# A change to a kernel

A Trainium2 kernel in raw Bass. Each change is traced through the code before it is run; then its result is given, and at the end why.

## The inputs

From the reference program:

~~~python
D_MODEL = 1024
BATCH = 1
SEQ = 256
DEPTH = 2
CTX_LEN = 256
GRID_W = 64
W_FOURIER = D_MODEL // 2
N_FOURIER_GROUPS = 4
W_SSM = D_MODEL // 2
SSM_GROUP = 16
N_SSM_GROUPS = W_SSM // SSM_GROUP
SSM_STATE = 64
DT_MIN = 1e-3
DT_MAX = 1e-1
D_FF = ((8 * D_MODEL // 3 + 255) // 256) * 256
N_EXPERTS = 8
TOP_K = 2
D_FF_EXPERT = 7 * D_MODEL // 2
N_DENSE = (DEPTH + 1) // 2
N_MOE = DEPTH // 2
OFF_SSM = W_FOURIER
OFF_GA = W_FOURIER + W_SSM
OFF_GB = OFF_GA + D_MODEL
IN_COLS = OFF_GB + D_MODEL
EPS = 1e-6
POS_BASE = 10000.0
kernel_name = 'fourier_s5_gated_moe_diffusion_block'
~~~

The reference program's inputs, by name, type and shape:

~~~text
x: float32 [1, 256, 1024]
c: float32 [1, 1024]
ctx: float32 [1, 256, 1024]
c_ctx: float32 [1024]
w_mod: float32 [2, 1024, 6144]
b_mod: float32 [2, 6144]
norm1_g: float32 [2, 1024]
norm2_g: float32 [2, 1024]
w_in: float32 [2, 1024, 3072]
w_four: float32 [2, 512, 1024]
ssm_a_re: float32 [2, 2, 32, 64]
ssm_a_im: float32 [2, 2, 32, 64]
ssm_log_dt: float32 [2, 2, 32]
ssm_b_re: float32 [2, 2, 32, 64, 16]
ssm_b_im: float32 [2, 2, 32, 64, 16]
ssm_c_re: float32 [2, 2, 32, 16, 64]
ssm_c_im: float32 [2, 2, 32, 16, 64]
ssm_d: float32 [2, 512]
w_glu_a: float32 [2, 512, 1024]
w_glu_b: float32 [2, 512, 1024]
w_out: float32 [2, 1024, 1024]
ffn_w_gate: float32 [1, 1024, 2816]
ffn_w_up: float32 [1, 1024, 2816]
ffn_w_down: float32 [1, 2816, 1024]
moe_w_router: float32 [1, 1024, 8]
moe_b_router: float32 [1, 8]
moe_w_gate: float32 [1, 8, 1024, 3584]
moe_w_up: float32 [1, 8, 1024, 3584]
moe_w_down: float32 [1, 8, 3584, 1024]
final_g: float32 [1024]
~~~

## The kernel

This version passes the check below. Parts that the changes do not touch are left out, as marked.

~~~python
from contextlib import ExitStack
import numpy as np
import concourse.bass as bass
from concourse import mybir
F32 = mybir.dt.float32
F32R = mybir.dt.float32r
I32 = mybir.dt.int32
U32 = mybir.dt.uint32
ALU = mybir.AluOpType
ACT = mybir.ActivationFunctionType
AX = mybir.AxisListType
P = 128
D = 1024
KD = D // P
CTX = 256
SEQ = 256
NT = CTX + SEQ
# ... lines 18 to 20 left out
CHUNK = 8
NCH = NT // CHUNK
ST = 64
SG = 16
FF = 2816
FB = FF // P
PARTS = (12, 10)
# ... lines 28 to 31 left out
RING = 3
MRING = 3
SLOT = 4096
# ... lines 35 to 38 left out
MOD_BATCH = (4, 8, 12, ADA_TILES)
FFN_MOD = 12
MOD_TILE = (0, 1, 2, 3, 4, 5, 7, 10, 11, 12, 13, 14)
MOD_BEHIND = (1, 2, 3, 4, 5, 6, 7, 10, 12, 13, 14, 15)
PAIR_TILE = (2, 4, 6, 11, 13, 15)
# ... lines 44 to 50 stand in the diff
C_FIRST = 282
C_TRI, C_IOTA, C_CS, C_CN, C_SN = 282, 410, 666, 922, 1434
# ... lines 53 to 83 left out
def program(nc, a, out, bps, cks, gds, uds, yds):
    top = ExitStack()
    with top:
        def sem(name):
            return top.enter_context(nc.semaphore(name))
        def sb(stack, name, shape, dt=F32):
            return stack.enter_context(nc.sbuf_tensor(name, shape, dt))
        ps = top.enter_context(nc.psum_tensor("ps", [P, 8, 512], F32))
        con = sb(top, "con", [P, C_N])
        hT = sb(top, "hT", [P, KD, NT])
# ... lines 94 to 99 left out
        pick = sb(top, "pick", [P, 15])
# ... lines 101 to 108 left out
        ones = con[:, C_ONE:C_ONE + P]
# ... lines 110 to 118 left out
        landed = [sem(f"landed{i}") for i in range(RING)]
# ... lines 120 to 123 left out
        mod_rows_done = sem("mod_rows_done")
# ... lines 125 to 128 left out
        bbar_ready = sem("bbar_ready")
        powers_made = sem("powers_made")
# ... lines 131 to 137 stand in the diff
        u_stored = sem("u_stored")
        pack_in = sem("pack_in")
# ... lines 140 to 142 left out
        sq_ready = sem("sq_ready")
# ... lines 144 to 147 left out
        a_copied = sem("a_copied")
        mixed_high = sem("mixed_high")
# ... lines 150 to 155 stand in the diff
        dense_done = sem("dense_done")
        side_done = sem("side_done")
        bank_free = [sem(f"bank_free{i}") for i in range(8)]
        scan_step = sem("scan_step")
        mix_ready = sem("mix_ready")
# ... lines 161 to 165 left out
        def dense(keys, banks):
            for n, key in enumerate(keys):
                b = banks[n % len(banks)]
                bank_of[key] = (b, uses[b])
                uses[b] += 1
                dense_order.append(key)
        def side(keys, banks=(4, 5, 6, 7)):
            for n, key in enumerate(keys):
# ... lines 174 to 176 left out
                if key[0] == "lag":
                    lag_at[key] = ITS * key[1] + 4 * key[2] + 3
                else:
                    side_order.append(key)
        def blocks_of(l, names):
# ... lines 182 to 188 stand in the diff
             + [("dft2", 0, m, s) for m in range(4) for s in range(2)], (5, 6, 7))
        side([("lag", 0, mh) for mh in range(2)], (4,))
        side([("turn", 1, n, r) for n in range(3) for r in range(2)])
# ... lines 192 to 197 stand in the diff
                ffn_keys += [("gate", 0, m), ("up", 0, m)]
            ffn_keys += [("down" + str(part), 0, m) for m in range(8)]
        dense(ffn_keys[:4], (4, 5, 6, 7))
        dense(ffn_keys[4:], (0, 1, 4, 5))
        dense([("ss", 1, 0), ("inv", 1, 0)], (6, 7))
# ... lines 203 to 207 left out
        dense(blocks_of(1, ("out",)), range(8))
# ... lines 209 to 214 stand in the diff
                return ps[:, b, :], dense_done, bank_free[b], dense_at[key], n
            if key in lag_at:
                return ps[:, b, :], lags_done, bank_free[b], lag_at[key], n
            return ps[:, b, :], side_done, bank_free[b], side_at[key], n
        def bank_for(pe, key):
            bank, _, free, _, n = place(key)
            if n:
                pe.wait_ge(free, n)
            return bank
# ... lines 224 to 227 left out
        def taken(eng, key):
            _, _, free, _, n = place(key)
            eng.wait_ge(free, n + 1)
# ... lines 231 to 235 left out
        def reads_stored(l, n, b):
            return 16 * (sum(READ_BUF[l][i] == b for i in range(n + 1)) + (l and READ_BUF[0].count(b)))
        split_tiles = ffn_tiles + [("w_in", 1, 1), ("w_in", 1, 0)]
        out_tiles = [("w_out", 1, 0), ("w_out", 1, 1)]
# ... lines 240 to 246 left out
        for i, key in enumerate(ffn_tiles):
# ... lines 248 to 254 left out
        stream_at = {k: i for i, k in enumerate(stream)}
        slot_at, use_at, before_at = [], [], []
        first = stream_at[ffn_tiles[0]]
        for i, key in enumerate(stream):
            if i < first:
                slot = i % RING
            elif key[0] == "mod":
                slot = (first + 2) % RING
            elif key in ffn_tiles[0:15]:
                slot = (first + ffn_tiles.index(key) % 2) % RING
            else:
                n_ = i - stream_at[ffn_tiles[15]]
                slot = (first + (1, 0, 2)[(n_ - (n_ > 0)) % 3]) % RING
# ... lines 268 to 305 left out
        aTl = sb(lows, "aTl", [P, KD, NT], F32R)
        ringl = [sb(lows, f"ringl{i}", [P, SLOT], F32R) for i in range(RING)]
        lows.close()
        early = ExitStack()
        aT = sb(early, "aT", [P, KD, NT])
        ring = [sb(early, f"ring{i}", [P, SLOT]) for i in range(RING)]
# ... lines 312 to 331 left out
        mixed_low = ExitStack()
        Gl = sb(mixed_low, "Gl", [P, KD, NT], F32R)
        mixed_low.close()
        G = sb(mix, "G", [P, KD, NT])
        pack = sb(mix, "pack", [P, MB, NT])
# ... lines 337 to 342 stand in the diff
        Q = R3.rearrange("p (a m c) -> p a m c", a=4, m=4)
        par = ExitStack()
# ... lines 345 to 348 left out
        par.close()
        uF = sb(mix, "uF", [P, MB, NT])
        prep = ExitStack()
        BPh = [sb(prep, f"BPh{i}", [P, 2, 4, P]) for i in range(NBP - 1)]
        prep.close()
# ... lines 354 to 359 stand in the diff
        H = sb(mix, "H", [P, NCH + 1, 2, 32])
        sc1 = sb(mix, "sc1", [P, 2, 32])
        sc2 = sb(mix, "sc2", [P, 2, 32])
        work = ExitStack()
# ... lines 364 to 369 stand in the diff
        mix.close()
        BPs = [BP0] + BPh
        pack4 = pack[:].rearrange("p m (g c) -> p m g c", g=8)
        sg = sb(mid, "sg", [P, 2, NT])
# ... lines 374 to 385 stand in the diff
        moe = ExitStack()
# ... lines 387 to 406 left out
        S = sb(moe, "S", [P, 2, 2 * P], F32R)
# ... lines 408 to 458 left out
        for i_ in range(NE // 2):
# ... lines 460 to 487 left out
        def _(sp):
            sp.dma_start(silu_c[:], a["cT"]).then_inc(cond_in, 16)
            sp.dma_start(con[:, 0:C_FIRST], a["con"][:, 0:C_FIRST]).then_inc(con_in, 16)
            def ring_load(key):
# ... lines 492 to 495 left out
                if n == RING:
                    for i, key_ in enumerate((("mod", 0, 3), ("w_in", 0, 1))):
                        sp.dma_start(GR[:, SLOT * i:SLOT * i + SLOT], tile_src(key_)).then_inc(ahead_in[i], 16)
# ... lines 499 to 502 left out
                if key[0] == "bp":
# ... lines 504 to 510 stand in the diff
                    if before[0] == "mod" and before[2] >= FFN_MOD:
                        sp.wait_ge(mod_step, 2 * KD * (before[2] - FFN_MOD + 1))
                    elif before[0] == "mod":
                        sp.wait_ge(mod_rows_done, before[2] + 1)
# ... lines 515 to 518 left out
                sp.dma_start(ring[slot_at[n]][:, 0:src.shape[-1]], src).then_inc(landed[slot_at[n]], 16)
# ... lines 520 to 534 left out
            def ys_move(l, mh):
# ... lines 536 to 540 left out
                for j in range(CHUNK):
                    sp.dma_start(dv.rearrange("m (g p) (j c) -> j p (m g) c", p=SG, j=CHUNK)[j],
                                 yv[SG * j:SG * j + SG]).then_inc(y_stored[mh], 16)
                sp.wait_ge(y_stored[mh], 16 * CHUNK * (l + 1))
                sp.dma_start(pack[:, 2 * mh:2 * mh + 2, 0:CHUNK * n], dv.rearrange("m p c -> p m c")).then_inc(ys_in, 16)
# ... lines 546 to 591 left out
        def _(act):
# ... lines 593 to 616 left out
            def masked(l, n):
                c0 = 8 * (n // 2) + 4 * (n % 2)
                act.wait_ge(bbar_ready, l + 1)
                if n == 0:
                    for r in range(2):
                        _, done, _, at, _ = place(("turn", l, ITS - 1, r))
                        act.wait_ge(done, at + 1)
                if l == 1 and n == 0:
                    for b in range(2):
                        act.wait_ge(bw_stored[b], 16 * len(TURNED[b]))
                for c in range(2):
                    nc.scalar.activation(LBs[n][:].rearrange("p g r (c h) -> p c r g h", c=2)[:, c],
                                         raw[:, 0, :, c0:c0 + 4, :], ACT.Copy,
                                         scale=con[:, C_MC + c:C_MC + c + 1]).then_inc(b_masked, 1)
            def turned(l, n):
                mh, q = n // 4, n % 4
                b = 0 if n in TURNED[0] else 1
                BW = (BWs, BW1)[b]
                if l == 1 and TURNED[b].index(n):
                    act.wait_ge(bw_stored[b], 16 * TURNED[b].index(n))
                for r in range(2):
                    bank, free = arrived(act, ("turn", l, n, r))
                    dst = GR[:, SLOT * mh + D * q:SLOT * mh + D * q + D] if l == 0 else BW[:].rearrange("p g r c -> p (g r c)")
                    nc.scalar.activation(dst.rearrange("p (g r c) -> p r g c", g=4, r=2)[:, r],
                                         bank.rearrange("p (g c) -> p g c", g=4), ACT.Copy).then_inc(free, 1)
# ... lines 642 to 646 left out
            def store_reads(l, n):
                b = READ_BUF[l][n]
                o = 0 if n % 2 == 0 else SG
                act.wait_ge(c_made, ITS * l + n + 1)
                act.dma_start(cks[2 * l + n // 4][:, D * (n % 4):D * (n % 4) + D].rearrange("p (a c) -> p a c", a=8),
                              CWs[b][:].rearrange("p r g c -> p (r g) c")[:, :, o:o + P]).then_inc(cw_stored[b], 16)
            def store_lags(l, mh):
                act.wait_ge(g_made, 2 * l + mh + 1)
                act.dma_start(gds[l, 2 * mh:2 * mh + 2].rearrange("m p c -> p m c"), Gs[:]).then_inc(g_stored, 16)
            def stage_u(l, m):
# ... lines 657 to 663 stand in the diff
                                     bank.rearrange("p (c j) -> p j c", j=CHUNK), ACT.Copy).then_inc(free, 1)
                taken(act, key)
                act.dma_start(uds[l, m], stage[:, m, :]).then_inc(u_stored, 16)
            def stage_y(l, mh):
                n = NCH - HALF_C * l
                for c in range(2):
                    bank, free = arrived(act, ("Y", l, mh, c))
                    if mh == 0 and c == 0 and l == 0:
                        for b in range(4):
                            act.wait_ge(cw_stored[b], reads_stored(0, ITS - 1, b))
# ... lines 674 to 676 left out
                    dst = stage[:].rearrange("p m t -> p (m t)")[:, 16 * n * mh:16 * n * mh + 16 * n]
# ... lines 678 to 687 left out
            def evac(key, dst, func=ACT.Copy, cols=NT):
                bank, free = arrived(act, key)
                nc.scalar.activation(dst, bank[:, 0:cols], func).then_inc(free, 1)
            def weights_high(i):
# ... lines 692 to 694 left out
                n_ = stream_at[split_tiles[i]]
                act.wait_ge(landed[slot_at[n_]], 16 * use_at[n_])
                w_ = tile_src(split_tiles[i]).shape[-1]
                nc.scalar.activation(FWH[i % 2][:, 0:w_], ring[slot_at[n_]][:, 0:w_], ACT.Copy).then_inc(w_high, 1)
            def out_weights_high(i):
# ... lines 700 to 708 stand in the diff
                for kk in range(KD):
                    act.wait_ge(a_block, KD * (2 * l + n_) + kk + 1)
                    for s_ in range(lo // CTX, 2):
                        v = slice(256 * s_, 256 * s_ + 256)
                        last = nc.scalar.activation((aTh if split else aT)[:, kk, v], aT[:, kk, v], ACT.Identity,
# ... lines 714 to 720 left out
            for l in range(DEPTH):
                t0 = CTX * l
# ... lines 723 to 773 left out
                for m in range(8):
                    if l == 0 and m == 3:
                        for b in (2, 3):
                            act.wait_ge(cw_stored[b], reads_stored(0, ITS - 1, b))
# ... lines 778 to 780 left out
                    if l == 0 and m == 0:
                        act.wait_ge(c_made, ITS)
                        act.wait_ge(b_masked, 2 * ITS)
# ... lines 784 to 793 left out
                if l == 0:
                    for i in range(3, ITS):
# ... lines 796 to 816 stand in the diff
                        act.wait_ge(mix_ready, 8 + m + 1)
                        nc.scalar.activation(Gh[:, m, :], G[:, m, CTX:NT], ACT.Copy).then_inc(mixed_high, 1)
                    taken(act, ("glua", 1, 7))
# ... lines 820 to 822 left out
                if l == 0:
                    ahead = 2
                    for part, size in enumerate(PARTS):
                        m0 = part * PARTS[0]
# ... lines 827 to 845 left out
            for n_, g in enumerate((0, 2, 1, 3)):
                act.wait_ge(ftok_done, n_ + 1)
                nc.scalar.activation(ftokh[:, g // 2, (g % 2) * 512:(g % 2) * 512 + 512], ps[:, FTOK_BANK[g], :],
                                     ACT.Copy).then_inc(ftok_high, 1)
# ... lines 850 to 922 left out
        def _(dve):
# ... lines 924 to 1085 left out
            def out_powers(l, n):
                d, b = n % 2, READ_BUF[l][n]
                back = 2 + 2 * (l == 0)
                c0 = 8 * (n // 2) + 4 * d
                if n == 0:
                    if l == 0:
                        dve.wait_ge(u_stored, 16 * 4)
                    else:
                        for mh in range(2):
                            dve.wait_ge(y_stored[mh], 16 * CHUNK)
                if n >= back:
                    dve.wait_ge(lags_done, ITS * l + n - back + 1)
                    dve.wait_ge(cw_stored[b], reads_stored(l, n - back, b))
                v = CWs[b][:].rearrange("p r g (k h) -> p r g k h", h=SG)
                q0 = 0 if d else CHUNK
                V.tensor_copy(v[:, 0, :, q0, :], raw[:, 1, 0, c0:c0 + 4, :])
                V.tensor_scalar(v[:, 1, :, q0, :], raw[:, 1, 1, c0:c0 + 4, :], -1.0, None, ALU.mult)
                qs = slice(1, CHUNK + 1) if d else slice(0, CHUNK)
                ks = list(range(1, CHUNK + 1)) if d else list(range(CHUNK, 0, -1))
                spread(l, n, 1, [v[:, r, :, qs, :] for r in range(2)], ks).then_inc(c_made, 1)
                dve.wait_ge(c_made, ITS * l + n + 1)
            def lag_rows(l, mh):
                key = ("lag", l, mh)
                if 2 * l + mh:
                    dve.wait_ge(g_stored, 16 * (2 * l + mh))
                bank, free = arrived(dve, key)
                V.tensor_copy(Gs[:].rearrange("p m c -> p (m c)"), bank[:, 0:2 * GW]).then_inc(free, 1)
                taken(dve, key)
                o = SG * (CHUNK - 1)
                for m in range(2):
                    last = V.scalar_tensor_tensor(Gs[:, m, o:o + SG], con[:, C_E16:C_E16 + SG],
                                                  dskip[:, l, 2 * mh + m:2 * mh + m + 1], Gs[:, m, o:o + SG],
                                                  ALU.mult, ALU.add)
                last.then_inc(g_made, 1)
            def mod_columns(n_):
                lo, hi = (MOD_BATCH[n_ - 1] if n_ else 0), MOD_BATCH[n_]
# ... lines 1122 to 1127 left out
            def mod_add(i, blocks):
                if i not in MOD_TILE:
                    return
                t = FFN_MOD + MOD_TILE.index(i)
                n = stream_at[("mod", 0, t)]
# ... lines 1133 to 1144 stand in the diff
                            dve.wait_ge(mod_step, done + 2 * k + v - 1)
                            ins = V.scalar_tensor_tensor(sum_, wv_[:, k, :], silu4[:, k, 0, v:v + 1], sum_,
                                                         ALU.mult, ALU.add)
                        ins.then_inc(mod_step, 1)
            def norm_gain(l, n_):
                o = 32 if n_ else 8
                link(V.tensor_scalar(nsc[:, 2 * l + n_], modv[:, l, o:o + 8, :], 1.0, None, ALU.add))
# ... lines 1152 to 1158 stand in the diff
                V.reciprocal(rms[rows, 0:P], rms[rows, 0:P]).then_inc(inv_ready, 1)
            def norm(l, n_):
                lo = CTX if (l, n_) == (1, 1) else 0
# ... lines 1162 to 1184 left out
            def weights_low(i):
                s_, w_ = slot_at[stream_at[split_tiles[i]]], tile_src(split_tiles[i]).shape[-1]
                dve.wait_ge(w_high, i + 1)
                V.tensor_tensor(ringl[s_][:, 0:w_], ring[s_][:, 0:w_], FWH[i % 2][:, 0:w_].bitcast(F32),
                                ALU.subtract).then_inc(w_low, 1)
            def out_weights_low(i):
                s_ = slot_at[stream_at[out_tiles[i]]]
# ... lines 1192 to 1201 stand in the diff
                    v = hT[:, m, 256 * s_:256 * s_ + 256]
                    last = V.scalar_tensor_tensor(v, bank[:, 256 * s_ - lo:256 * s_ - lo + 256],
                                                  modv[:, l, gate + m, s_:s_ + 1], v, ALU.mult, ALU.add)
                last.then_inc(free, 1)
                if squares:
                    taken(dve, key)
                    square(m, lo)
            scans = [0]
            for l in range(DEPTH):
                t0 = CTX * l
                n_ = NT - t0
# ... lines 1213 to 1263 left out
                for m in range(8):
                    if l == 0 and m % 2 == 0:
                        in_powers(1, 4 + m // 2)
                    taken(dve, ("ga", l, m))
# ... lines 1268 to 1276 stand in the diff
                    V.tensor_tensor(aT[:, m, t0:NT], aT[:, m, t0:NT], bank[:, 0:n_], ALU.mult).then_inc(free, 1)
                    taken(dve, ("glua", l, m))
# ... lines 1279 to 1307 stand in the diff
                    mod_add(0, range(KD))
                    for part, size in enumerate(PARTS):
                        m0 = part * PARTS[0]
                        for m in range(m0, m0 + size):
                            taken(dve, ("gate", l, m))
                            bank, free = arrived(dve, ("up", l, m))
                            V.tensor_tensor(hid[:, m - m0, :], sg[:, m % 2, :], bank[:, 0:NT], ALU.mult).then_inc(free, 1)
# ... lines 1315 to 1474 left out
        def _(pe):
            mm = nc.tensor.matmul
            def mod_sums(t):
# ... lines 1478 to 1480 left out
                else:
                    n = stream_at[("mod", 0, t)]
                    pe.wait_ge(landed[slot_at[n]], 16 * use_at[n])
# ... lines 1484 to 1490 left out
                last.then_inc(mod_rows_done, 1)
            def mod_pair(t):
                pe.wait_ge(mod_step, 2 * KD * (t - FFN_MOD + 1))
                pe.wait_ge(mod_rows_taken, t // 4)
# ... lines 1495 to 1501 stand in the diff
                if t % 4 < 3:
# ... lines 1503 to 1511 left out
            def turn(l, n):
                b = n % NBP if l == 0 else 0
                pe.wait_ge(powers_made, ITS * l + n + 1)
# ... lines 1515 to 1519 left out
            def lags(l, n):
                b = READ_BUF[l][n]
                mh, q = n // 4, n % 4
                pe.wait_ge(c_made, ITS * l + n + 1)
                pe.wait_ge(b_masked, 2 * (ITS * l + n + 1))
                bank = bank_for(pe, ("lag", l, mh)) if q == 0 else place(("lag", l, mh))[0]
                o = GW * (q // 2) + (SG * (CHUNK - 1) if q % 2 else 0)
                s_ = 0 if q % 2 else SG
                for r in range(2):
                    for g in range(4):
                        rows = slice(32 * g, 32 * g + 32)
                        last = mm(bank[rows, o:o + P], LBs[n][:, g, r, :], CWs[b][:, r, g, s_:s_ + P],
                                  start=(q == 0 and r == 0), stop=(q == 3 and r == 1), skip_group_check=True)
                last.then_inc(lags_done, 1)
            pe.wait_ge(silu_c_ready, 1)
            pe.wait_ge(mod_bank_zero, 1)
            def slot(key):
                n = stream_at[key]
                pe.wait_ge(landed[slot_at[n]], 16 * use_at[n])
                return ring[slot_at[n]]
            def product(key, pairs, cols=NT, blocks=None):
                bank = bank_for(pe, key)
                for k, (w, x) in enumerate(pairs):
                    if blocks:
                        pe.wait_ge(blocks[0], blocks[1] + k + 1)
                    last = mm(bank[:, 0:cols], w, x, start=(k == 0), stop=(k == len(pairs) - 1))
                last.then_inc(place(key)[1], 1)
            def split_product(key, wh, wl, xh, xl, n, m0, tile):
                bank = bank_for(pe, key)
# ... lines 1549 to 1562 stand in the diff
                bank = bank_for(pe, ("ss", l, n))
# ... lines 1564 to 1570 stand in the diff
                g0 = 2 if (l, n) == (1, 1) else 0
                rows = slice(32 * g0, P)
                bank = bank_for(pe, ("inv", l, n))
# ... lines 1574 to 1577 left out
                last.then_inc(dense_done, 1)
# ... lines 1579 to 1586 left out
            def split_outputs():
                banks = [bank_for(pe, ("out", 1, m)) for m in range(8)]
                highs = [v.rearrange("p (k c) -> p k c", k=KD) for v in (OH0[:], OHs[:, 1, :])]
                lows_ = [ringl[slot_at[stream_at[out_tiles[h]]]][:].rearrange("p (k c) -> p k c", k=KD) for h in range(2)]
# ... lines 1591 to 1597 stand in the diff
                for h in range(2):
                    pe.wait_ge(w_low, len(split_tiles) + h + 1)
                    for m in range(4):
                        for k in range(KD):
# ... lines 1602 to 1611 stand in the diff
                    pe.wait_ge(w_high, i + 1)
                    wh = FWH[i % 2][:].rearrange("p (k c) -> p k c", k=KD)
                    wl = ringl[slot_at[stream_at[split_tiles[i]]]][:].rearrange("p (k c) -> p k c", k=KD)
                    banks = [bank_for(pe, (name, 1, m)) for m in range(4)]
# ... lines 1616 to 1620 left out
                    if name == "u":
# ... lines 1622 to 1626 left out
                        for m in range(4):
# ... lines 1628 to 1631 left out
                            last.then_inc(dense_done, 1)
                    else:
# ... lines 1634 to 1638 left out
                        for m in range(4):
# ... lines 1640 to 1642 left out
                            last.then_inc(dense_done, 1)
            def state_inputs():
                w = GR[:, SLOT:2 * SLOT].rearrange("p (k c) -> p k c", k=KD)
                banks = [bank_for(pe, ("u", 0, m)) for m in range(4)]
# ... lines 1647 to 1652 left out
            def first_hidden():
                wh, wl = (v.rearrange("p (u k c) -> p u k c", u=2, k=KD)
# ... lines 1655 to 1670 left out
            for l in range(DEPTH):
                t0 = CTX * l
# ... lines 1673 to 1760 left out
                for name, tile in ((("gb", 4),) if l == 0 else (("ga", 2), ("gb", 4))):
# ... lines 1762 to 1776 left out
                for mh in range(2):
                    w = slot(("ck", l, mh))[:].rearrange("p (m d r g c) -> p m d r g c", m=2, d=2, r=2, g=4)
                    banks = [bank_for(pe, ("Y", l, mh, c)) for c in range(2)]
# ... lines 1780 to 1794 left out
                    if mh == 0:
                        pe.wait_ge(toep_in, 16 * CHUNK * (l + 1))
# ... lines 1797 to 1815 left out
                for name in ("glub", "glua"):
                    w = slot(("w_" + name[:3] + "_" + name[3], l, 0))[:].rearrange("p (k c) -> p k c", k=MB)
# ... lines 1818 to 1841 stand in the diff
                    for i_, (name, _, t) in enumerate(ffn_tiles):
                        pe.wait_ge(w_high, i_ + 1)
                        part = int(name[-1]) if name[-1] in "01" else None
                        w_ = tile_src(ffn_tiles[i_]).shape[-1]
                        low = ringl[slot_at[stream_at[ffn_tiles[i_]]]][:, 0:w_]
                        if i_ == 0:
                            first_hidden()
                        elif part is None:
                            wh, wl = (v.rearrange("p (u k c) -> p u k c", u=2, k=KD) for v in (FWH[i_ % 2][:], low))
# ... lines 1851 to 1857 stand in the diff
                            wh, wl = (v.rearrange("p (k c) -> p k c", k=PARTS[part])
                                      for v in (FWH[i_ % 2][:, 0:w_], low))
                            for m in range(2):
                                split_product((name[4:], l, 2 * t + m), wh[:, :, P * m:P * m + P],
# ... lines 1862 to 1885 left out
            mm(ps[:, 7, 32:40], ones, sel[:, 1, :], start=False, stop=True).then_inc(rank_done, 1)
# ... lines 1887 to 2091 left out
~~~

## The check

Each version is built for the chip and then run in the instruction-level simulator with its race detector on. The run must end, and the outputs must be finite and agree with the reference within bounds. A version can fail by a data race, a semaphore race, a deadlock, NaN or inf, wrong values, a read of memory that it has not written, or a refusal by the build. The simulator fills memory that was never written with NaN and refuses most reads of bytes that still belong to an earlier tile.

## Change 1, to the kernel above

~~~diff
--- before.py
+++ after.py
@@ -44,7 +44,7 @@
 ROWS_TILE = (4, 11, 15)
 ITS = 2 * MB
 NBP = 5
-READ_BUF = ((3, 2, 0, 1, 3, 2, 0, 1), (0, 1, 0, 1, 0, 1, 0, 1))
+READ_BUF = ((3, 2, 0, 1, 3, 2, 0, 1), (4, 5, 0, 1, 4, 5, 0, 1))
 TURNED = ((0, 1, 2, 4, 6), (3, 5, 7))
 HALF_C = NCH // 2
 C_ID, C_ONE, C_SEL, C_E16, C_MC = 0, 128, 256, 264, 280
@@ -131,7 +131,7 @@
         bw_stored = [sem(f"bw_stored{i}") for i in range(2)]
         c_made = sem("c_made")
         b_masked = sem("b_masked")
-        cw_stored = [sem(f"cw_stored{i}") for i in range(4)]
+        cw_stored = [sem(f"cw_stored{i}") for i in range(6)]
         lags_done = sem("lags_done")
         g_made = sem("g_made")
         g_stored = sem("g_stored")
@@ -150,6 +150,8 @@
         mixed_rest = sem("mixed_rest")
         w_high = sem("w_high")
         w_low = sem("w_low")
+        mix_w_high = sem("mix_w_high")
+        mix_w_low = sem("mix_w_low")
         hid_high = sem("hid_high")
         hid_low = sem("hid_low")
         a_ready = sem("a_ready")
@@ -182,7 +184,7 @@
             return [(n, l, m) for n in names for m in range(4 if n in ("u", "f") else 8)]
         dense([("ss", 0, 0), ("inv", 0, 0)], (0, 1))
         dense(blocks_of(0, ("u",)), (4, 5, 6, 7))
-        dense(blocks_of(0, ("ga", "f", "gb", "ya", "glub", "glua", "out")) + [("ss", 0, 1), ("inv", 0, 1)], (0, 1))
+        dense(blocks_of(0, ("ga", "f", "gb", "ya", "glub", "glua")), (0, 1))
         side([("turn", 0, n, r) for n in range(ITS) for r in range(2)])
         side([("E", 0, m, d) for m in range(4) for d in range(2)])
         side([("dft1", 0, m, t) for m in range(4) for t in range(4)]
@@ -192,6 +194,8 @@
         side([("Y", 0, mh, c) for mh in range(2) for c in range(2)])
         side([("turn", 1, n, r) for n in range(3, ITS) for r in range(2)])
         side([("lag", 1, mh) for mh in range(2)])
+        dense(blocks_of(0, ("out",))[:4], (4, 5, 6, 7))
+        dense(blocks_of(0, ("out",))[4:] + [("ss", 0, 1), ("inv", 0, 1)], (0, 1))
         ffn_keys = []
         for part, size in enumerate(PARTS):
             for m in range(part * PARTS[0], part * PARTS[0] + size):
@@ -209,6 +213,8 @@
         dense([("ss", 1, 1), ("inv", 1, 1)], (2, 3))
         dense_at = {k: i for i, k in enumerate(dense_order)}
         side_at = {k: i for i, k in enumerate(side_order)}
+        def hidh(k):
+            return hidh0[:, k, :] if k < 8 else hidh1[:, k - 8, :]
         def place(key):
             b, n = bank_of[key]
             if key in dense_at:
@@ -337,6 +343,10 @@
         out_high = ExitStack()
         OHs = sb(out_high, "OHs", [P, 2, SLOT], F32R)
         out_high.close()
+        out0_high = ExitStack()
+        sb(out0_high, "below", [P, 2048])
+        OW = sb(out0_high, "OW", [P, 2, SLOT], F32R)
+        out0_high.close()
         GR = sb(mix, "GR", [P, 2 * SLOT])
         G2 = GR[:, 0:SLOT].rearrange("p (k t) -> p k t", k=KD)
         R3 = GR[:, SLOT:2 * SLOT]
@@ -354,6 +364,10 @@
         turns = ExitStack()
         BW1 = sb(turns, "BW1", [P, 4, 2, P])
         turns.close()
+        reads = ExitStack()
+        sb(reads, "under", [P, 1024])
+        CWh = [sb(reads, f"CWh{i}", [P, 2, 4, (CHUNK + 1) * SG]) for i in range(2)]
+        reads.close()
         out_high2 = ExitStack()
         OH0 = sb(out_high2, "OH0", [P, SLOT], F32R)
         out_high2.close()
@@ -364,6 +378,7 @@
         cw_ = 2 * 4 * (CHUNK + 1) * SG
         CWs = [sb(work, f"CW{i}", [P, 2, 4, (CHUNK + 1) * SG]) for i in range(2)]
         CWs += [GR[:, SLOT - i * cw_:SLOT - i * cw_ + cw_].rearrange("p (r g c) -> p r g c", r=2, g=4) for i in (1, 2)]
+        CWs += CWh
         Gs = sb(work, "Gs", [P, 2, GW])
         work.close()
         stage = sb(mix, "stage", [P, MB, NT])
@@ -374,12 +389,18 @@
         ffn_whole = ExitStack()
         hid = sb(ffn_whole, "hid", [P, max(PARTS), NT])
         ffn_whole.close()
+        squares = ExitStack()
+        SQ = sb(squares, "SQ", [P, KD, NT])
+        squares.close()
         ffn = ExitStack()
         hidl = sb(ffn, "hidl", [P, max(PARTS), NT], F32R)
-        hidh = sb(ffn, "hidh", [P, max(PARTS), NT], F32R)
-        FWH = [sb(ffn, f"FWH{i}", [P, SLOT], F32R) for i in range(2)]
+        acc = sb(ffn, "acc", [P, 2, 2, 512])
+        sb(ffn, "gap", [P, 256])
+        FWH1 = sb(ffn, "FWH1", [P, SLOT], F32R)
         aTh = sb(ffn, "aTh", [P, KD, NT], F32R)
-        acc = sb(ffn, "acc", [P, 3, 2, 512])
+        hidh0 = sb(ffn, "hidh0", [P, 8, NT], F32R)
+        FWH = [sb(ffn, "FWH0", [P, SLOT], F32R), FWH1]
+        hidh1 = sb(ffn, "hidh1", [P, max(PARTS) - 8, NT], F32R)
         ffn.close()
         mid.close()
         early.close()
@@ -504,7 +525,7 @@
                     for b in range(2):
                         sp.wait_ge(bw_stored[b], 16 * sum(n_ < 4 * (key[2] + 1) for n_ in TURNED[b]))
                 if key[0] == "ck":
-                    for b in range(4):
+                    for b in range(6):
                         sp.wait_ge(cw_stored[b], reads_stored(key[1], 4 * key[2] + 3, b))
                 if before_at[n] is not None:
                     before = stream[before_at[n]]
@@ -657,7 +678,7 @@
                 key = ("u", l, m)
                 bank, free = arrived(act, key)
                 if l == 1 and m == 0:
-                    for b in range(4):
+                    for b in range(6):
                         act.wait_ge(cw_stored[b], reads_stored(1, ITS - 1, b))
                     act.wait_ge(g_stored, 16 * 4)
                 nc.scalar.activation(stage[:, m, :].rearrange("p (j c) -> p j c", j=CHUNK),
@@ -700,9 +721,16 @@
                 n_ = stream_at[out_tiles[i]]
                 act.wait_ge(landed[slot_at[n_]], 16 * use_at[n_])
                 nc.scalar.activation(OH0[:] if i == 0 else OHs[:, 1, :], ring[slot_at[n_]][:], ACT.Copy).then_inc(w_high, 1)
+            def mixed_weights_high(i):
+                n_ = stream_at[("w_out", 0, i)]
+                act.wait_ge(landed[slot_at[n_]], 16 * use_at[n_])
+                if i == 0:
+                    for m in range(8):
+                        taken(act, ("ya", 0, m))
+                nc.scalar.activation(OW[:, 1 - i, :], ring[slot_at[n_]][:], ACT.Copy).then_inc(mix_w_high, 1)
             def hidden_high(m, m0):
                 taken(act, ("up", 0, m))
-                nc.scalar.activation(hidh[:, m - m0, :], hid[:, m - m0, :], ACT.Copy).then_inc(hid_high, 1)
+                nc.scalar.activation(hidh(m - m0), hid[:, m - m0, :], ACT.Copy).then_inc(hid_high, 1)
             def shift(l, n_):
                 lo = CTX if (l, n_) == (1, 1) else 0
                 split = (l, n_) in ((0, 1), (1, 0))
@@ -796,21 +824,28 @@
                         turned(1, i)
                     mod_rows(10)
                 for m in range(8):
-                    if l == 0 and m >= 4:
-                        masked(1, m - 4)
-                        store_reads(1, m - 4)
+                    if l == 0:
+                        for k in {3: range(4), 5: range(4, 8)}.get(m, ()):
+                            masked(1, k)
+                        for k in {2: (0, 1), 3: (2,), 5: (3,), 6: (4,), 7: (5,)}.get(m, ()):
+                            store_reads(1, k)
                     evac(("glub", l, m), aT[:, m, t0:NT], ACT.Sigmoid, n)
                 if l == 1:
                     out_weights_high(0)
                 if l == 0:
                     mod_rows(11)
-                    act.wait_ge(mix_ready, 8)
+                    store_reads(1, 6)
+                    store_lags(1, 0)
+                    store_reads(1, 7)
+                    mixed_weights_high(0)
+                    for m in range(8):
+                        act.wait_ge(mix_ready, m + 1)
+                        nc.scalar.activation(aTl[:, m, :], G[:, m, :], ACT.Copy).then_inc(mixed_high, 1)
+                    mixed_weights_high(1)
+                    store_lags(1, 1)
+                    for b in range(6):
+                        act.wait_ge(cw_stored[b], reads_stored(1, ITS - 1, b))
                     weights_high(0)
-                    for k in range(4, 8):
-                        masked(1, k)
-                        store_reads(1, k)
-                    for mh in range(2):
-                        store_lags(1, mh)
                     weights_high(1)
                 if l == 1:
                     for m in range(8):
@@ -1133,12 +1168,12 @@
                 wv_ = ring[slot_at[n]][:].rearrange("p (k c) -> p k c", k=KD)
                 if blocks[0] == 0:
                     dve.wait_ge(landed[slot_at[n]], 16 * use_at[n])
-                    if t >= FFN_MOD + 3:
-                        dve.wait_ge(mod_rows_done, (t - 3) // 2 * 2 + 2)
+                    if t >= FFN_MOD + 2:
+                        dve.wait_ge(mod_rows_done, (t - 2) // 2 * 2 + 2)
                 done = 2 * KD * (t - FFN_MOD)
                 for k in blocks:
                     for v in range(2):
-                        sum_ = acc[:, t % 3, v, :]
+                        sum_ = acc[:, t % 2, v, :]
                         if k == 0:
                             ins = V.tensor_scalar(sum_, wv_[:, k, :], silu4[:, k, 0, v:v + 1], None, ALU.mult)
                         else:
@@ -1152,7 +1187,7 @@
                 link(V.tensor_tensor(nsc[:, 2 * l + n_], nsc[:, 2 * l + n_],
                                      gains[:, 2 * l + n_, :].unsqueeze(2).to_broadcast([P, KD, 2]), ALU.mult))
             def square(m, lo):
-                V.tensor_tensor(aT[:, m, lo:NT], hT[:, m, lo:NT], hT[:, m, lo:NT], ALU.mult).then_inc(sq_ready, 1)
+                V.tensor_tensor((aT if lo else SQ)[:, m, lo:NT], hT[:, m, lo:NT], hT[:, m, lo:NT], ALU.mult).then_inc(sq_ready, 1)
             def invert(l, n_):
                 taken(dve, ("ss", l, n_))
                 rows = slice(ST if (l, n_) == (1, 1) else 0, P)
@@ -1192,10 +1227,17 @@
                 dve.wait_ge(w_high, len(split_tiles) + i + 1)
                 V.tensor_tensor(ringl[s_][:], ring[s_][:], (OH0[:] if i == 0 else OHs[:, 1, :]).bitcast(F32),
                                 ALU.subtract).then_inc(w_low, 1)
+            def mixed_weights_low(i):
+                s_ = slot_at[stream_at[("w_out", 0, i)]]
+                dve.wait_ge(mix_w_high, i + 1)
+                V.tensor_tensor(ringl[s_][:], ring[s_][:], OW[:, 1 - i, :].bitcast(F32), ALU.subtract).then_inc(mix_w_low, 1)
+            def mixed_low(m):
+                dve.wait_ge(mixed_high, m + 1)
+                V.tensor_tensor(Gl[:, m, :], G[:, m, :], aTl[:, m, :].bitcast(F32), ALU.subtract).then_inc(mixed_rest, 1)
             def hidden_low(m, m0):
                 dve.wait_ge(hid_high, m + 1)
                 V.tensor_tensor(hidl[:, m - m0, :], hid[:, m - m0, :],
-                                hidh[:, m - m0, :].bitcast(F32), ALU.subtract).then_inc(hid_low, 1)
+                                hidh(m - m0).bitcast(F32), ALU.subtract).then_inc(hid_low, 1)
             def residual(key, l, m, gate, lo, squares=True):
                 bank, free = arrived(dve, key)
                 for s_ in range(lo // CTX, 2):
@@ -1268,9 +1310,15 @@
                     bank, free = arrived(dve, ("ya", l, m))
                     V.tensor_tensor(G[:, m, t0:NT], G[:, m, t0:NT], bank[:, 0:n_], ALU.mult).then_inc(free, 1)
                 if l == 0:
-                    for k in range(4):
+                    for k in range(ITS):
                         out_powers(1, k)
+                        if k == 5:
+                            lag_rows(1, 0)
                 for m in range(8):
+                    if l == 0 and m == 3:
+                        lag_rows(1, 1)
+                    if l == 0 and m == 4:
+                        mixed_weights_low(0)
                     taken(dve, ("glub", l, m))
                     taken(dve, ("gb", l, m))
                     bank, free = arrived(dve, ("glua", l, m))
@@ -1279,29 +1327,28 @@
                     g2 = G2[:, m, t0:NT].rearrange("p (c j) -> p c j", j=CHUNK)
                     link(V.tensor_tensor(g2, g2, aT[:, m, t0:NT].rearrange("p (j c) -> p c j", j=CHUNK)[:, :, ::-1], ALU.mult))
                     V.tensor_tensor(G[:, m, t0:NT], G[:, m, t0:NT], G2[:, m, t0:NT], ALU.add).then_inc(mix_ready, 1)
-                if l == 0:
-                    lag_rows(1, 0)
+                    if l == 0 and m:
+                        mixed_low(m - 1)
+                if l == 0:
+                    mixed_low(7)
+                    mixed_weights_low(1)
                 if l == 1:
                     out_weights_low(0)
                     for m in range(8):
-                        dve.wait_ge(mixed_high, m + 1)
+                        dve.wait_ge(mixed_high, KD + m + 1)
                         V.tensor_tensor(Gl[:, m, t0:NT], G[:, m, t0:NT], Gh[:, m, :].bitcast(F32),
                                         ALU.subtract).then_inc(mixed_rest, 1)
                     out_weights_low(1)
                 for m in range(8):
                     residual(("out", l, m), l, m, 16, t0)
-                    if l == 0 and m < 4:
-                        out_powers(1, 4 + m)
                     if l == 0 and m == 4:
                         weights_low(0)
-                    if l == 0 and m == 5:
-                        lag_rows(1, 1)
                 if l == 0:
                     mod_columns(2)
                     norm_gain(0, 1)
                 norm(l, 1)
                 if l == 0:
-                    for b in range(4):
+                    for b in range(6):
                         dve.wait_ge(cw_stored[b], reads_stored(1, ITS - 1, b))
                     dve.wait_ge(g_stored, 16 * 4)
                     tile = 0
@@ -1495,7 +1542,7 @@
                 for i in (t - 1, t):
                     for v in range(2):
                         g, r = 32 * (2 * (i % 2) + v), 2 * (i % 4) + v
-                        last = mm(ps[g:g + 8, 2, :], pick[:, 7 - r:15 - r], acc[:, i % 3, v, :],
+                        last = mm(ps[g:g + 8, 2, :], pick[:, 7 - r:15 - r], acc[:, i % 2, v, :],
                                   start=(i % 4 < 2), stop=(i % 4 >= 2), skip_group_check=True)
                 last.then_inc(mod_rows_done, 2)
             def mod_turn(t):
@@ -1549,14 +1596,14 @@
                 for k in range(n):
                     if m0 is not None:
                         pe.wait_ge(hid_high, m0 + k + 1)
-                    mm(bank, wh[:, k, :], xh[:, k, :], start=(k == 0), stop=False)
+                    mm(bank, wh[:, k, :], xh(k), start=(k == 0), stop=False)
                 for k in range(n):
                     if m0 is not None:
                         pe.wait_ge(hid_low, m0 + k + 1)
                     mm(bank, wh[:, k, :], xl[:, k, :], start=False, stop=False)
                 pe.wait_ge(w_low, tile)
                 for k in range(n):
-                    last = mm(bank, wl[:, k, :], xh[:, k, :], start=False, stop=(k == n - 1))
+                    last = mm(bank, wl[:, k, :], xh(k), start=False, stop=(k == n - 1))
                 last.then_inc(place(key)[1], 1)
             def sums(l, n):
                 g0 = 2 if (l, n) == (1, 1) else 0
@@ -1564,7 +1611,8 @@
                 for k in range(KD):
                     pe.wait_ge(sq_ready, KD * (2 * l + n) + k + 1)
                     for g in range(g0, 4):
-                        last = mm(bank[32 * g:32 * g + 32, 0:P], ones[:, 0:32], aT[:, k, P * g:P * g + P],
+                        x = SQ if (l, n) in ((0, 1), (1, 0)) else aT
+                        last = mm(bank[32 * g:32 * g + 32, 0:P], ones[:, 0:32], x[:, k, P * g:P * g + P],
                                   start=(k == 0), stop=(k == KD - 1))
                 last.then_inc(dense_done, 1)
             def inverse_rows(l, n):
@@ -1591,7 +1639,7 @@
                 for h in range(2):
                     pe.wait_ge(w_high, len(split_tiles) + h + 1)
                     for k in range(KD):
-                        pe.wait_ge(mixed_high, k + 1)
+                        pe.wait_ge(mixed_high, KD + k + 1)
                         for m in range(4):
                             mm(banks[4 * h + m][:, 0:SEQ], highs[h][:, k, P * m:P * m + P], Gh[:, k, :],
                                start=(k == 0), stop=False)
@@ -1602,10 +1650,41 @@
                             mm(banks[4 * h + m][:, 0:SEQ], lows_[h][:, k, P * m:P * m + P], Gh[:, k, :],
                                start=False, stop=False)
                         for k in range(KD):
-                            pe.wait_ge(mixed_rest, k + 1)
+                            pe.wait_ge(mixed_rest, KD + k + 1)
                             last = mm(banks[4 * h + m][:, 0:SEQ], highs[h][:, k, P * m:P * m + P], Gl[:, k, CTX:NT],
                                       start=False, stop=(k == KD - 1))
                         last.then_inc(dense_done, 1)
+            def split_mixed():
+                for h in range(2):
+                    wh = OW[:, 1 - h, :].rearrange("p (k c) -> p k c", k=KD)
+                    wl = ringl[slot_at[stream_at[("w_out", 0, h)]]][:].rearrange("p (k c) -> p k c", k=KD)
+                    if h == 0:
+                        banks = [bank_for(pe, ("out", 0, m)) for m in range(4)]
+                        pe.wait_ge(mix_w_high, 1)
+                        for k in range(KD):
+                            pe.wait_ge(mixed_high, k + 1)
+                            for m in range(4):
+                                mm(banks[m], wh[:, k, P * m:P * m + P], aTl[:, k, :], start=(k == 0), stop=False)
+                        pe.wait_ge(mix_w_low, 1)
+                        for m in range(4):
+                            for k in range(KD):
+                                mm(banks[m], wl[:, k, P * m:P * m + P], aTl[:, k, :], start=False, stop=False)
+                            for k in range(KD):
+                                pe.wait_ge(mixed_rest, k + 1)
+                                last = mm(banks[m], wh[:, k, P * m:P * m + P], Gl[:, k, :], start=False, stop=(k == KD - 1))
+                            last.then_inc(dense_done, 1)
+                    else:
+                        pe.wait_ge(mix_w_high, 2)
+                        for m in range(4):
+                            bank = bank_for(pe, ("out", 0, 4 + m))
+                            for k in range(KD):
+                                mm(bank, wh[:, k, P * m:P * m + P], aTl[:, k, :], start=(k == 0), stop=False)
+                            for k in range(KD):
+                                mm(bank, wh[:, k, P * m:P * m + P], Gl[:, k, :], start=False, stop=False)
+                            pe.wait_ge(mix_w_low, 2)
+                            for k in range(KD):
+                                last = mm(bank, wl[:, k, P * m:P * m + P], aTl[:, k, :], start=False, stop=(k == KD - 1))
+                            last.then_inc(dense_done, 1)
             def split_inputs():
                 for name, i in (("u", len(ffn_tiles)), ("f", len(ffn_tiles) + 1)):
                     t0 = CTX if name == "f" else 0
@@ -1818,24 +1897,21 @@
                     pe.wait_ge(ys_in, 16 * 2 * (l + 1))
                     for m in range(8):
                         product((name, l, m), [(w[:, k, P * m:P * m + P], pack[:, k, 0:CHUNK * n]) for k in range(MB)], n_)
-                        if l == 0 and name == "glub" and m >= 4:
-                            lags(1, m - 4)
+                        if l == 0 and name == "glub" and m >= 3:
+                            lags(1, m - 3)
+                        if l == 0 and name == "glua" and m < 2:
+                            lags(1, 6 + m)
                         if l == 0 and name == "glub" and m == 0:
                             mod_turn(10)
                     if l == 0 and name == "glub":
                         mod_sums(11)
+                        lags(1, 5)
                 if l == 0:
                     mod_turn(11)
                 if l:
                     split_outputs()
-                for h in range(2 if l == 0 else 0):
-                    w = slot(("w_out", l, h))[:].rearrange("p (k c) -> p k c", k=KD)
-                    for m in range(4):
-                        product(("out", l, 4 * h + m),
-                                [(w[:, k, P * m:P * m + P], G[:, k, t0:NT]) for k in range(KD)], n_,
-                                blocks=(mix_ready, 8 * l) if h + m == 0 else None)
-                        if l == 0 and 1 <= 4 * h + m <= 4:
-                            lags(1, 3 + 4 * h + m)
+                if l == 0:
+                    split_mixed()
                 sums(l, 1)
                 inverse_rows(l, 1)
                 if l == 0:
@@ -1851,7 +1927,7 @@
                             for m in range(2):
                                 for u, n_u in enumerate(("gate", "up")):
                                     split_product((n_u, l, 2 * t + m), wh[:, u, :, P * m:P * m + P],
-                                                  wl[:, u, :, P * m:P * m + P], aTh, aTl, KD, None, i_ + 1)
+                                                  wl[:, u, :, P * m:P * m + P], lambda k: aTh[:, k, :], aTl, KD, None, i_ + 1)
                                 if m == 0 and i_ in PAIR_TILE:
                                     mod_pair(FFN_MOD + 2 * PAIR_TILE.index(i_) + 1)
                         else:
~~~

### Trace

1. Hunks in order.
- READ_BUF[1] becomes (4,5,0,1,4,5,0,1); `cw_stored` grows to 6; `mix_w_high` and `mix_w_low` are new.
- ("out",0,0..3) move to banks 4-7. ("out",0,4..7), ss and inv stay on 0,1.
- `hidh(k)` selects `hidh0` or `hidh1`. OW overlays GR and uF, CWh overlays H.
- SQ is new. The ffn stack is reordered and `acc` shrinks to two slots.
- SP and ACT waits cover six buffers. `mixed_weights_high`, the aTl copies and earlier masked/store_reads calls are added.
- `mod_add` and `mod_pair` use t % 2. `square` writes SQ when lo is 0.
- DVE gains `mixed_low` and `mixed_weights_low`, and does all eight out_powers before glub.
- `split_product` takes a function; `sums` reads SQ for (0,1) and (1,0); `split_mixed` replaces the plain product; lags move.

2. Bank and count order. PE issues out 0-3, then 4-7, then ss and inv, the order of the two new `dense` calls, so the `dense_done` indices agree. Bank 4 previously holds ("lag",1,0) and bank 5 ("lag",1,1). Their `free` increments come from `lag_rows`, at k == 5 and m == 3 on DVE, both ahead of the residuals. PE issues all lags before split_mixed. This closes.

3. Does the out_powers/lags/store_reads ring lock up? For l=1, back is 2.
- out_powers(1,0) and (1,1) need no lag. ACT at m=2 stores both, then evacuates glub 2.
- ACT at m=3 masks 0..3, then store_reads(1,2) wants c_made 11. That needs lag 0, issued after glub 3 on bank 1, free since glub 1's evacuation. Lag 0 needs b_masked 18, already issued.
- At m=5, store_reads(1,3) needs lag 1, issued after glub 4, whose bank was freed at m=2.
- At m=7, store_reads(1,5) needs lag 3, after glub 6, freed by evacuation 4.
- out_powers(1,6) needs lag 4, after glub 7. out_powers(1,7) needs lag 5, after `mod_sums(11)`, whose full body is left out.
- Lag 6 follows glua 0 and wants c_made 15; lag 7 wants c_made 16. Both come before DVE enters its glub loop.
- lag_rows(1,1) at m=3 wants g_stored 48, from store_lags(1,0), which ACT issues without needing mix_ready.
No cycle appears in the printed lines.

4. CWs reuse. Buffer 4 is rewritten at n=4 after lags_done for n=2 and `reads_stored(1,2,4)` = 16, covering the n=0 store. Buffer 0 at n=6 waits its layer-0 stores plus 16 for n=2. CWh lies over H, and out_powers(1,0) waits y_stored on both halves, hence after the Y products. Closed.

5. Split mix order. ACT writes aTl[m] after mix_ready m+1, by which time DVE has consumed aT[m]. `mixed_low(m)` waits mixed_high m+1 and overwrites G[m] in place as Gl. PE waits mixed_high k+1, mix_w_high, mix_w_low and mixed_rest. Layer 1's `KD + k + 1` matches the eight increments added by layer 0. For h=1 the Gl and aTl reads follow waits already satisfied for h=0. All matmul operands are F32R. OW[:,0], written second, follows all eight mix_ready values, so G2 is spent. Counts close.

6. acc with two slots. t=14 now waits mod_rows_done (12//2)*2+2 = 14: the twelve mod_sums increments plus one pair. t=16 waits 16, t=18 waits 18. The slot owner t-2 belongs to the pair just counted, so overwriting is ordered. Could it deadlock? mod_pair(13) runs in tile 2 after m == 0, and the DVE call of mod_add(2, ...) is in lines left out, so its position relative to tile 2's evacuations is open; no verdict is drawn.

7. Where does SQ lie? The lines are consecutive: `hid = sb(ffn_whole, ...)`, close, `SQ = sb(squares, "SQ", [P, KD, NT])`, close, then `hidl = sb(ffn, "hidl", ...)` first in ffn. hid, SQ and hidl thus start at the same byte, as hidl's in-place use over hid shows. SQ is 8 blocks of 512 floats; hidl is 12 such blocks. SQ[:, m] is exactly hidl[:, m] for m = 0..7.

8. First use, sums(0,1). The residual of ("out",0,0) writes SQ[:,0] while PE still works on out 4-7 with OW, aTl and Gl. hid is not in use yet. Whether SQ reaches G depends on the mix allocations left out in lines 312 to 331. The ffn stack's new order with its 256-word gap looks fitted to G and OW, which suggests separation but does not prove it. This use is left without a fault.

9. Second use, sums(1,0). It reads `x = SQ if (l, n) in ((0, 1), (1, 0)) else aT` after sq_ready reaches 8*2 + k + 1. The squares of the new hT must come after the last update of layer 0, the residual of ("down1",0,m). `square(m, 0)` then selects SQ because lo is 0.

10. What is PE reading then? For down1, n = 10: split_product runs `mm(bank, wh[:, k, :], xl[:, k, :], ...)`, with the low half of hid the only matching xl. The output blocks are m = 0..7 and each reads hidl blocks 0..9 in full. Block 0's completion lets DVE run residual("down1",0,0). In the printed residual, squares default to True, and after `taken(dve, key)` comes `square(m, lo)` at once, writing SQ[:,0] = hidl[:,0].

11. Is there a wait that holds that square until down1 7 is done? `arrived` waits only for that key's dense_done. PE cannot be finished with all eight either: FFN banks are 0,1,4,5, so down1 4 must wait for a bank freed by down1 0's residual, whose square follows directly. PE therefore still has to read hidl[:,0] for later blocks, and no semaphore orders those reads against the DVE write. The old destination aT was spent by then, since its last gate and up products precede down1.

12. Could the squares be deferred? The down1 call is within lines left out, and `squares=False` with a later loop would avoid it. The default and the inline form make that the less likely reading. The Trainium skill says the engines are independent processors ordered only by semaphores, so nothing else separates the two.

13. Weighing. The lag ring, mix split and semaphore counts close. The strongest fault is SQ over live hidl during down1: a DVE write against PE reads on the same SBUF bytes, which the race detector should report before wrong values are compared. The acc wait in step 6 and the position of SQ against G in step 8 are secondary risks. The forecast is a data race, with the unseen down1 call as the main doubt.

Verdict before the run: it fails with a data race (chance of passing: 36 in 100).

### Result

The version failed with a data race.

~~~text
RaceCondition: Single-core race (core 0)
WRITE(SQ) without proper synchronization with prior op READ(hidl) which is PE instruction #2669, but this WRITE is only synchronized with PE instructions through #2654.
Prior Instruction I-10344 :  PE Matmult out=[dt.float32@ps_set+512:[[4096, 128], [1, 512]]] in=[dt.float32r@hidl_set:[[6144, 128], [1, 512]], dt.float32r@FWH1_set+128:[[4096, 128], [1, 128]]] start_tensor_calc=False stop_tensor_calc=False tile_size=(128, 128) tile_position=(0, 0) 
Current Instruction I-4752 : DVE TensorTensor wait:S[bank_free0]>=39 out=[dt.float32@SQ_set:[[4096, 128], [1, 512]]] in=[dt.float32@hT_set:[[4096, 128], [1, 512]], dt.float32@hT_set:[[4096, 128], [1, 512]]] op=AluOpType.mult  update:S[sq_ready]++1
~~~

## Trying a fix

Steps 7 and 9 to 11 found it: DVE I-4752, after `bank_free0` reaches 39 (("down1",0,0) taken), writes SQ over `hidl`, which PE #2669 still reads; its wait covers PE only through #2654. Only ("out",0) squares need SQ, since `aTl` occupies `aT` then; later ones return to `aT`.

~~~diff
--- before.py
+++ after.py
@@ -1187,6 +1187,6 @@
                 link(V.tensor_tensor(nsc[:, 2 * l + n_], nsc[:, 2 * l + n_],
                                      gains[:, 2 * l + n_, :].unsqueeze(2).to_broadcast([P, KD, 2]), ALU.mult))
-            def square(m, lo):
-                V.tensor_tensor((aT if lo else SQ)[:, m, lo:NT], hT[:, m, lo:NT], hT[:, m, lo:NT], ALU.mult).then_inc(sq_ready, 1)
+            def square(m, lo, to=aT):
+                V.tensor_tensor(to[:, m, lo:NT], hT[:, m, lo:NT], hT[:, m, lo:NT], ALU.mult).then_inc(sq_ready, 1)
             def invert(l, n_):
                 taken(dve, ("ss", l, n_))
@@ -1248,5 +1248,5 @@
                 if squares:
                     taken(dve, key)
-                    square(m, lo)
+                    square(m, lo, SQ if key[:2] == ("out", 0) else aT)
             scans = [0]
             for l in range(DEPTH):
@@ -1612,5 +1612,5 @@
                     pe.wait_ge(sq_ready, KD * (2 * l + n) + k + 1)
                     for g in range(g0, 4):
-                        x = SQ if (l, n) in ((0, 1), (1, 0)) else aT
+                        x = SQ if (l, n) == (0, 1) else aT
                         last = mm(bank[32 * g:32 * g + 32, 0:P], ones[:, 0:32], x[:, k, P * g:P * g + P],
                                   start=(k == 0), stop=(k == KD - 1))
~~~

The down1 squares and `sums(1, 0)` return to `aT`, whose gate and up readers precede down1 on PE, as in the passing kernel. `sums(0, 1)` keeps SQ, away from `aTl`. No count or allocation changes. A left-out direct call of `square` would now write `aT`, which `sums` reads outside (0, 1). The main doubt is a later race in layer 1, where the reordered ffn tiles meet left-out mix allocations; the check had not reached that part. Chance of passing: 77 in 100.

The patched version passed the check.

The run confirms that sending the down squares back to `aT` removes the reported race and that no second failure showed in the simulator; the patched version was not run on a chip. The patch cures the fault. It gives up SQ for (1, 0) and keeps the split mix with SQ for (0, 1). Moving the SQ allocation off `hidl` would also remove the overlap, but whether there is room for it cannot be read from the printed lines, and no run tried it.

## Why change 1 failed

When one engine reads a tensor and another writes a second tensor on the same bytes, the write has to be ordered after the last read that still needs the old data. The overlap comes from `squares` being closed before `ffn` opens, and the change adds no wait for the later down products before the squares. Before the change `aT`, a separate allocation from `hidl`, took these squares. The Trainium skill's architecture page says engines synchronise only through semaphores; on a chip an early square could replace low halves that PE still needs.

The trace in hindsight. Steps 7, 10 and 11 decided it, and they hold. The result settles step 12's doubt: a square is issued to SQ with no order against later reads of `hidl`. Step 10's down call rested on left-out lines, and the message bears it out: PE reads `hidl` for bank 1, which the printed `dense` calls give to ("down1",0,1). Step 8, on SQ against G, and step 6, on the two `acc` slots, also rested on left-out lines; the patched version keeps SQ for the first use and both `acc` slots, and passes in the simulator. Step 3 left the body of `mod_sums(11)` open.

To carry over. When a scratch buffer is placed over a tensor of a later phase, list every call that writes it and check each against the reads of that tensor that still need its data. Here the test on `lo` in `square` and the tuple in `sums` agree on SQ for (1, 0); that writer and reader agree does not show that the bytes are free.
